# A change to a kernel

A Trainium2 kernel in raw Bass. Each change is traced through the code before it is run; then its result is given, and at the end why.

## The inputs

From the reference program:

~~~python
D_MODEL = 2048
BATCH = 1
SEQ = 256
DEPTH = 1
CTX_LEN = 256
GRID_W = 64
N_MOD = 6
HG_WIDTH = D_MODEL // 2
HG_DK = 128
HG_HEADS = HG_WIDTH // HG_DK
HG_DV = HG_WIDTH // HG_HEADS
HG_CHUNK = 64
HEAD_DIM = 128
ATT_WIDTH = D_MODEL // 2
ATT_HEADS = ATT_WIDTH // HEAD_DIM
ATT_KV_HEADS = ATT_HEADS // 4
ATT_GROUP = ATT_HEADS // ATT_KV_HEADS
KV_WIDTH = ATT_KV_HEADS * HEAD_DIM
WINDOW = 128
ATT_BLOCK = 128
ROPE_THETA = 10000.0
D_FF = 256 * ((8 * D_MODEL // 3 + 255) // 256)
CONV_W = 3
EPS = 1e-6
PROJ_SIZES = (HG_WIDTH, HG_WIDTH, HG_WIDTH, HG_WIDTH, HG_WIDTH, ATT_WIDTH, KV_WIDTH, KV_WIDTH, D_MODEL, D_MODEL)
PROJ_TOTAL = sum(PROJ_SIZES)
F32 = jnp.float32
DEPTH_2 = 2
CHUNK = 64
Q_BLOCK = 128
ROPE_THETA_2 = 500000.0
NORM_EPS = 1e-6
NEG_INF = -1e30
PLE_DIM = 256
A_HEADS = 6
A_Q_RANK = 384
A_KV_RANK = 256
A_NOPE = 128
A_ROPE = 64
A_V = 128
A_WIDTH = A_HEADS * A_V
B_HEADS = 5
B_WIDTH = B_HEADS * HEAD_DIM
IDX_HEADS = 8
IDX_DIM = 64
TOPK_MAX = 256
C_QK = 64
def setup_inputs(seed=0):
    out = dict(first_inputs(seed))
    for name, value in second_inputs(seed + 1).items():
        if name != "x":
            out[name + "_2"] = value
    return out
def setup_inputs(seed=0):
    import zlib
    import numpy as np
    out = dict(_drawn_inputs(seed))
    spreads = {}
    factors = {'b_ada': 3.333,
     'hgrn_lower_bounds': 8.0,
     'q_norm_g': 7.763,
     'k_norm_g': 8.0,
     'attn_sink': 8.0,
     'conv_b': 8.0,
     'norm_g_2': 4.572,
     'q_norm_g_2': 8.0,
     'kv_norm_g_2': 8.0,
     'lam_q1_2': 4.286,
     'lam_k1_2': 8.0,
     'lam_q2_2': 3.212,
     'lam_k2_2': 8.0,
     'subln_g_2': 8.0,
     'final_g_2': 2.789}
    for name, (base, spread) in spreads.items():
        noise = np.random.default_rng([zlib.crc32(name.encode()), seed]).standard_normal(out[name].shape)
        drawn = base * np.exp(spread * noise) if base else spread * noise
        out[name] = __import__('jax').numpy.asarray(drawn.astype(out[name].dtype))
    for name, factor in factors.items():
        out[name] = (out[name] * factor).astype(out[name].dtype)
    return out
~~~

## The kernel

This version passes the check below. Parts that the changes do not touch are left out, as marked.

~~~python
from contextlib import ExitStack
import numpy as np
import concourse.bass as bass
from concourse import mybir
F32 = mybir.dt.float32
F32R = mybir.dt.float32r
I32 = mybir.dt.int32
ALU = mybir.AluOpType
ACT = mybir.ActivationFunctionType
AX = mybir.AxisListType
P = 128
D = 2048
T = 256
NB = T // P
# ... lines 15 to 23 left out
HG, HEADS1, CHUNK = 1024, 8, 64
# ... lines 25 to 82 left out
def program(nc, stream, x, ctx, bounds, k1, k2, cols, rows, rows2, pos, p_t, w_idx, w_uq, w_ukv, w_ple, final_g,
            out):
    with ExitStack() as stack:
        def sem(name):
            return stack.enter_context(nc.semaphore(name))
# ... lines 88 to 124 left out
        bound = sb(over, "bound", [P, 2, 2 * HG])
        logf = sb(over, "logf", [P, NB, 2 * HG])
# ... lines 127 to 154 left out
        z_f = sb(over_f, "z_f", [P, NB, 3 * HG])
# ... lines 156 to 158 left out
        hg_tmp = sb(over, "hg_tmp", [P, HG])
# ... lines 160 to 181 left out
        aff2 = sb(over_y, "aff2", [P, 2, 2, T])
        over_y.close()
        ffn = sb(over, "ffn", [P, NB, D])
        ff_a = sb(over, "ff_a", [P, NB, NW])
        ff_u = sb(over, "ff_u", [P, NB, NW])
        ff_c = sb(over, "ff_c", [P, 4, T])
        ff_h = sb(over, "ff_h", [P, 4, T])
        ff_w = sb(over, "ff_w", [P, 16])
        over.close()
        over = ExitStack()
        angle = sb(over, "angle", [P, 4, NB, 56])
        lam_tmp = sb(over, "lam_tmp", [P, DEPTH_2 * 2, 64])
        over.close()
        mix_s = sb(stack, "mix_s", [P, 2, NK])
        mix_p = sb(stack, "mix_p", [P, 2, NK])
        mix_p2 = sb(stack, "mix_p2", [P, 2, NK])
        mix_pt = sb(stack, "mix_pt", [P, 3, P])
        twice = sb(stack, "twice", [P, NB, 2, 2, 64])
        twice_t = sb(stack, "twice_t", [P, 2, T])
        wi = sb(stack, "wi", [P, KT, HI])
        wi_part = sb(stack, "wi_part", [P, KT, 2 * HI], F32R)
        idx_t = sb(stack, "idx_t", [2 * HI, T])
        idx_w = sb(stack, "idx_w", [P, NB, HI])
        score = sb(stack, "score", [P, NK])
        best = sb(stack, "best", [P, NB, 8])
        pt = sb(stack, "pt", [P, 2, T])
        row2 = sb(stack, "row2", [P, ROWS2_W])
        pos_f = sb(stack, "pos_f", [P, NB])
        pos_i = sb(stack, "pos_i", [P, NB], I32)
        over = ExitStack()
        un = sb(over, "un", [P, NB, D])
        aff3 = sb(over, "aff3", [P, 2, 2, T])
        over.close()
        over = ExitStack()
        ple = sb(over, "ple", [P, 2, D])
        pg_sig = sb(over, "pg_sig", [P, 2, NB, NW])
        pg_tmp = sb(over, "pg_tmp", [P, 2, NB, NW])
        over.close()
        over = ExitStack()
        last_g = sb(over, "last_g", [P, D])
        last = sb(over, "last", [P, NB, D])
        over.close()
        z2 = sb(stack, "z2", [P, NB, Z2])
        def part1(name):
            return const1[:, K1[name][0]:K1[name][1]]
        def part2(name):
            return const2[:, K2[name][0]:K2[name][1]]
        def vec(name):
            return col[:, COLS[name][0]:COLS[name][1]]
        def each(name):
            return row[:, ROWS[name][0]:ROWS[name][1]]
        def wide(ap, n):
            return ap.unsqueeze(2).broadcast_to([P, ap.shape[1], n])
        def over_heads(ap, n):
            return ap.unsqueeze(1).broadcast_to([P, n, ap.shape[1]])
        def heads(ap, n):
            return ap.rearrange("p (h e) -> p h e", h=n)
        mix_pts = (mix_pt, heads(mix_p2[:, 0], 3))
        ident = part2("ident")
        causal = part2("causal")
        scan = [part1("scan")[:, n * P:(n + 1) * P] for n in range(6)]
        after = [part1("after")[:, n * P:(n + 1) * P] for n in range(2)]
        units = [(hf, d, bi, bi if d == 0 else 1 - bi) for hf in range(2) for d in range(2) for bi in range(NB)]
        sums = [(d, b, hf) for d in range(2) for b in range(NB) for hf in range(2)]
        scored = [(hd, b) for hd in range(HEADS1) for b in range(NB)]
        landed = [sem(f"landed{r}") for r in range(RING)]
        hi_ready = sem("hi_ready")
        split = sem("split")
        used = sem("used")
        acc_empty = [sem(f"acc_empty{s}") for s in range(2)]
        work_full = [sem(f"work_full{b}") for b in range(4)]
        work_empty = [sem(f"work_empty{b}") for b in range(4)]
        turn_hi = sem("turn_hi")
        ms_ready = sem("ms_ready")
        root_ready = sem("root_ready")
        sq_ready = sem("sq_ready")
        sq_used = sem("sq_used")
        const_in, x_here, row_in, const1_in = sem("const_in"), sem("x_here"), sem("row_in"), sem("const1_in")
        cols_full = [sem(f"cols_full{s}") for s in range(2)]
        cols_used = [sem(f"cols_used{s}") for s in range(2)]
# ... lines 262 to 268 stand in the diff
        qk_ready, att_neg, att_exp, att_prob, att_hi = (
            sem("qk_ready"), sem("att_neg"), sem("att_exp"), sem("att_prob"), sem("att_hi"))
        att_done, h_in = sem("att_done"), sem("h_in")
        y_ready, h_ready, normed_ready = sem("y_ready"), sem("h_ready"), sem("normed_ready")
        ff_conv, ff_silu, ff_mul, ff_hi, ff_lo = (
            sem("ff_conv"), sem("ff_silu"), sem("ff_mul"), sem("ff_hi"), sem("ff_lo"))
        rows2_in, angle_ready, lam_sum = sem("rows2_in"), sem("angle_ready"), sem("lam_sum")
        rope_ready, lam_exp = sem("rope_ready"), sem("lam_exp")
        uq_in, idx_in, ple_in, last_in, out_done = (
            sem("uq_in"), sem("idx_in"), sem("ple_in"), sem("last_in"), sem("out_done"))
        ffn_done, un_ready, idx_hi, idx_split = sem("ffn_done"), sem("un_ready"), sem("idx_hi"), sem("idx_split")
        c_scaled, c_turned, a_roped = sem("c_scaled"), sem("c_turned"), sem("a_roped")
        b_roped, idx_rel, mix_neg, mix_exp = sem("b_roped"), sem("idx_rel"), sem("mix_neg"), sem("mix_exp")
        pair_ready, gate_silu, mixed = sem("pair_ready"), sem("gate_silu"), sem("mixed")
        c_neg, c_exp = sem("c_neg"), sem("c_exp")
        turned_in, pg_done, last_ready = sem("turned_in"), sem("pg_done"), sem("last_ready")
        block = stack.enter_context(nc.Block())
        @block.sync
        def _(sp):
            def step(i):
                for j in range(UNIT):
                    src = stream[i * UNIT + j]
                    sp.wait_ge(split, i * UNIT + j + 1)
                    sp.dma_start(raw[:, j % RING].rearrange("p k n -> p (k n)"), src).then_inc(landed[j % RING], 16)
            repeat(sp, 0, STEPS, step)
        @block.gpsimd
        def _(pool):
            pool.dma_start(col[:], cols).then_inc(const_in, 16)
            pool.dma_start(const2[:], k2).then_inc(const_in, 16)
            pool.dma_start(x_in[:, 0], x).then_inc(x_here, 16)
            pool.dma_start(x_in[:, 1], ctx).then_inc(x_here, 16)
            pool.dma_start(row[:], rows.partition_broadcast(P)).then_inc(row_in, 16)
# ... lines 301 to 306 stand in the diff
            pool.dma_start(row2[:], rows2.partition_broadcast(P)).then_inc(rows2_in, 16)
            pool.dma_start(pos_i[:], pos).then_inc(rows2_in, 16)
            for l in range(DEPTH_2):
                if l:
                    pool.wait_ge(h_ready, 2 * l + 1)
                pool.dma_start(wi[:], w_idx[l]).then_inc(idx_in, 16)
                pool.dma_start(uq[:], w_uq[l]).then_inc(uq_in, 16)
                pool.dma_start(ukv[:], w_ukv[l]).then_inc(uq_in, 16)
                pool.wait_ge(turned_in, l + 1)
                pool.dma_start(ple[:], w_ple[l]).then_inc(ple_in, 16)
                pool.dma_start(pt[:], p_t[l]).then_inc(ple_in, 16)
            pool.wait_ge(pg_done, DEPTH_2 * 4)
            pool.dma_start(last_g[:], final_g.partition_broadcast(P)).then_inc(last_in, 16)
            pool.wait_ge(last_ready, 1)
            pool.dma_start(out, last[:]).then_inc(out_done, 16)
            pool.wait_ge(out_done, 16)
        @block.tensor
        def _(pe):
            at = Place()
            pe.sem_inc(used, RING)
            def transpose(to, of):
                return pe.transpose(to, of, ident)
            def begin(bank):
                pe.wait_ge(work_empty[bank], at.take(bank))
            def half_unit(hu, slot, hi, lo, kt, bank, start, stop, more=()):
                pe.wait_ge(split, hu + RING + 1)
                for kk in range(2):
                    for hi_, lo_, bank_ in ((hi, lo, bank), *more):
                        for b in range(NB):
                            to = acc[:, bank_ + b, :]
                            own = hi_[:, kt + kk, b * P:(b + 1) * P]
                            rest = lo_[:, kt + kk, b * P:(b + 1) * P]
                            pe.matmul(to, own, w_hi[:, slot, kk], start=start and kk == 0, stop=False)
                            pe.matmul(to, own, w_lo[:, slot, kk], start=False, stop=False)
                            mm = pe.matmul(to, rest, w_hi[:, slot, kk], start=False, stop=stop and kk == 1)
                mm.then_inc(used, 1)
            def product(hu, hi, lo, s, item, n=UNIT, kt=0, slot=0, behind=None):
                pe.wait_ge(acc_empty[s], 2 * item + 2)
                for j in range(n):
                    half_unit(hu + j, (slot + j) % RING, hi, lo, kt + 2 * j, 2 * s, j == 0, j == n - 1)
                    if behind:
                        behind(j)
            def pairs(n, hi, lo, behind=None, source=None, pieces=None):
                hu0, (n0, n1) = at.hu, at.items
                def pair(i, first=False):
                    for s, first_item in ((0, n0), (1, n1)):
                        def piece(j):
                            at_j = i * 2 * UNIT + s * UNIT + j
                            if at_j in pieces:
                                pieces[at_j]()
                        after_ = piece if pieces else None
                        if first and s == 0:
                            first_product(hu0, hi, lo, s, n0, source, after_)
                        else:
                            product(i * (2 * UNIT) + (hu0 + s * UNIT), hi, lo, s, i + first_item, behind=after_)
                        if behind:
                            behind(i, s)
                if source:
                    pair(0, True)
                if pieces:
                    for i in range(1 if source else 0, n):
                        pair(i)
                else:
                    repeat(pe, 1 if source else 0, n, pair)
                at.hu += n * 2 * UNIT
                at.items = [n0 + n, n1 + n]
            def ada_product(hu, s, item, js):
                for j in js:
                    if j == 0:
                        pe.wait_ge(acc_empty[s], item * 2 + 2)
                    pe.wait_ge(split, hu + (j + RING + 1))
                    for kk in range(2):
                        for w in (w_hi, w_lo):
                            mm = pe.matmul(acc[0:4, 2 * s, :], cond[:, 2 * j + kk, :], w[:, j % RING, kk],
                                           start=j + kk == 0 and w is w_hi,
                                           stop=j == UNIT - 1 and kk == 1 and w is w_lo)
                    mm.then_inc(used, 1)
            def ada_pick(s, item, turn_):
                pe.wait_ge(acc_empty[s], item * 2 + 4)
                pe.wait_ge(cols_used[s], turn_ + 1)
# ... lines 387 to 445 left out
            def log_sum(n):
                d, b, hf = sums[n]
                if n == 0:
                    pe.wait_ge(const1_in, 16)
                    pe.wait_ge(log_f, 1)
                begin(n % 4)
                cut = slice(d * HG + hf * NW, d * HG + (hf + 1) * NW)
# ... lines 453 to 456 left out
            def final_state(n):
# ... lines 458 to 460 left out
                for hh in range(4):
                    for b in range(NB):
                        at0 = hf * NW + hh * P
                        mm = pe.matmul(work[:, n, hh * P:(hh + 1) * P], z_f[:, b, d * HG + at0:d * HG + at0 + P],
                                       z_f[:, b, Z_V + at0:Z_V + at0 + P], start=b == 0, stop=b == NB - 1)
                mm.then_inc(work_full[n], 1)
            def decays():
                pe.wait_ge(log_f, 2)
                begin(3)
                for d in range(2):
                    for hd in range(HEADS1):
                        for b in range(NB):
                            o = (d * HEADS1 + hd) * 4 + 2 * b
                            mm = pe.matmul(work[:, 3, o:o + 2], logf[:, b, d * HG + hd * P:d * HG + (hd + 1) * P],
# ... lines 475 to 487 left out
            def scans(u):
                hf, d, bi, b = units[u]
                lf = logf[:, b, d * HG + hf * NW:d * HG + (hf + 1) * NW]
# ... lines 491 to 822 left out
        def _(act):
# ... lines 824 to 885 left out
                for kk in range(2):
                    k = 2 * g + kk
                    of = work[:, m % 4, kk * T:(kk + 1) * T]
                    if shift is None:
                        act.activation(tmp[:, m % 2, kk], of, ACT.Identity, scale=scale[:, k:k + 1])
                    else:
                        act.activation(tmp[:, m % 2, kk], of, ACT.Identity, scale=scale[:, k:k + 1], bias=shift(k))
                act.drain()
                copy(hi[:, 2 * g:2 * g + 2, :], tmp[:, m % 2]).then_inc(turn_hi, 1)
            def along(j, group, half=False):
                if half:
                    gs = range(RING, UNIT) if j == RING - 1 else ()
                else:
                    gs = range(RING) if j == RING - 1 else (j,) if RING <= j < UNIT else ()
                for g in gs:
                    group(g)
            def ahead():
                for j in range(RING):
                    high(at.hu, j)
            def root(n):
                act.wait_ge(ms_ready, at.norm())
                act.activation(rstd[:, 0:n], stat[:, 0:n], ACT.Sqrt).then_inc(root_ready, 1)
            def square_sums(sources, junk_):
                for n, src in enumerate(sources):
                    if n:
                        act.drain()
                    ins = act.activation(junk_(n), src, ACT.Square, accum_out=stat[:, n:n + 1])
                ins.then_inc(sq_ready, 1)
            act.wait_ge(const_in, 32)
            act.activation(cond_f[:], vec("cond").rearrange("p (k c) -> p k c", c=2), ACT.Silu).then_inc(cond_hi, 1)
            act.wait_ge(cond_hi, 1)
            copy(cond[:, :, 0:2], cond_f[:]).then_inc(cond_hi, 1)
            def row_squares(m):
                act.wait_ge(x_here, 32)
                if m:
                    act.drain()
                ins = act.activation(junk[:], x_in[:, m // NB, m % NB], ACT.Square, accum_out=stat[:, m:m + 1])
                if m == 2 * NB - 1:
                    ins.then_inc(sq_ready, 1)
            pieces = {17 + 2 * m: lambda m=m: row_squares(m) for m in range(2 * NB)}
            pieces[28] = lambda: root(2 * NB)
            ada(ADA_FIRST // 2, pieces)
            ahead()
            act.wait_ge(mod_ready, 1)
            def turned_both(m):
                n = m % 2
                turned_scaled(m // 2, m, (a1_hi, a2_hi)[n], aff, scale_col[:, n, :], lambda k: mod[:, k, n:n + 1])
            def along_both(j, group):
                for m in range(8) if j == RING - 1 else (2 * j, 2 * j + 1) if RING <= j < UNIT else ():
                    group(m)
            hu0, at.hu = at.hu, at.hu + SHARED_STEPS * UNIT
            def read_shared(i):
                item_done(i * UNIT + (hu0 + UNIT))
                copy(z[:, 0, bass.ds(i * NW, NW)], acc[:, 0, :]).then_inc(acc_empty[0], 1)
                if isinstance(i, int) and i == SHARED_STEPS - 1:
                    copy(z_kv[:, 0, :], acc[:, 2, :]).then_inc(acc_empty[1], 1)
                else:
                    copy(z_f[:, 0, bass.ds(i * NW, NW)], acc[:, 2, :]).then_inc(acc_empty[1], 1)
            def shared(i, first=False):
                for j in range(UNIT):
                    if not (first and j < RING):
                        high(i * UNIT + hu0, j)
                    if first:
                        along_both(j, turned_both)
                    if j == RING - 2 and not first:
                        read_shared(i - 1)
            shared(0, True)
            repeat(act, 1, SHARED_STEPS, shared)
            read_shared(SHARED_STEPS - 1)
            at.items = [m + SHARED_STEPS for m in at.items]
            def read_alone(i, s):
                copy(z[:, 0, bass.ds(i * (2 * NW) + (SHARED_STEPS + s) * NW, NW)], acc[:, 2 * s, :]
                     ).then_inc(acc_empty[s], 1)
            def all_read():
                for s in range(2):
                    act.wait_ge(acc_empty[s], 2 * at.items[s] + 2)
            def sigmoid_f(zz):
                all_read()
                act.activation(zz[:, :, 0:2 * HG], zz[:, :, 0:2 * HG], ACT.Sigmoid).then_inc(sig_f, 1)
            def bound_exps():
# ... lines 966 to 975 stand in the diff
                act.activation(o_fwd[:, n % 2].rearrange("p h e -> p (h e)"), work[:, n % 4, :], ACT.Exp
                               ).then_inc(work_empty[n % 4], 1)
            def log_x():
                act.activation(logf[:], z[:, :, 0:2 * HG], ACT.Ln).then_inc(log_f, 1)
            def state_out(n):
                full(n)
                copy(state0[:, 4 * n:4 * n + 4, :], heads(work[:, n, :], 4)).then_inc(work_empty[n], 1)
            def decay_exp():
                full(3)
                act.activation(decay[:].rearrange("p h c -> p (h c)"), work[:, 3, 0:64], ACT.Exp
                               ).then_inc(work_empty[3], 1)
            def queries_silu():
# ... lines 988 to 994 stand in the diff
            pairs(ALONE_PAIRS, read_alone, pieces=pieces)
            all_read()
            rest_hu = at.hu
            def rest(p):
                for j in range(RING):
                    high(rest_hu + p * RING, j)
            def rest_rows(n):
                mod_rows(rest_hu + (n + 1) * UNIT, n % 2)
            def flat(ap):
                return ap.rearrange("p h e -> p (h e)")
            def grow():
                full(0)
                act.activation(flat(grown[:, 0]), work[:, 0, :], ACT.Exp)
                act.activation(flat(grown[:, 1]), work[:, 0, :], ACT.Exp, scale=-1.0).then_inc(work_empty[0], 1)
                full(1)
                act.activation(flat(grown[:, 2]), work[:, 1, :], ACT.Exp).then_inc(work_empty[1], 1)
                full(2)
                act.activation(flat(grown[:, 3]), work[:, 2, :], ACT.Exp).then_inc(work_empty[2], 1)
            grow()
            for u, (hf, d, bi, b) in enumerate(units):
                for g in range(2):
                    full(g)
                    copy(flat(grown_t[:, g]), work[:, g, :]).then_inc(work_empty[g], 1)
                at.take(2)
                for _ in range(2 - bi):
                    at.take(3)
                if u:
                    rest_rows(u - 1)
                rest(2 * u)
                if u + 1 < len(units):
                    grow()
                rest(2 * u + 1)
                at.take(0)
                at.take(1)
                if d == 0:
                    act.wait_ge(work_full[1], at.uses[1])
                    copy(flat(o_fwd[:, b]), work[:, 1, :]).then_inc(work_empty[1], 1)
            rest(2 * len(units))
            rest_rows(len(units) - 1)
            act.activation(z[:, :, Z_G:Z_G + HG], z[:, :, Z_G:Z_G + HG], ACT.Silu).then_inc(g_silu, 1)
            for b in range(NB):
                act.wait_ge(sq_used, b + 1)
                act.activation(hg_tmp[:], z[:, b, Z_Q:Z_Q + HG], ACT.Square).then_inc(sq_ready, 1)
            root(NB * HEADS1)
            for g in range(HEADS1 // 2):
                turned(g, a2_hi)
            for n in range(2 * NB):
                act.wait_ge(sq_used, 3 + n)
                b = n % NB
                if n < NB:
                    act.activation(att_tmp[:], z[:, b, Z_AK:Z_AK + 10 * P], ACT.Square).then_inc(sq_ready, 1)
                else:
                    act.activation(att_tmp[:, 0:KV1 * P], z_kv[:, b, KV1 * P:2 * KV1 * P], ACT.Square
                                   ).then_inc(sq_ready, 1)
            root(NB * (10 + KV1))
            for g in range(5):
                full(g % 4)
                to = att_k[:, :, 0:T] if g == 0 else att_q[:, 2 * g - 2:2 * g, :]
                copy(to, work[:, g % 4, :].rearrange("p (k t) -> p k t", k=2)).then_inc(work_empty[g % 4], 1)
            full(1)
            copy(att_k[:, :, T:2 * T], work[:, 1, :].rearrange("p (k t) -> p k t", k=2)).then_inc(work_empty[1], 1)
            def att_softmax(n):
                hd, b = scored[n]
                act.wait_ge(att_neg, n + 1)
                act.activation(att_p[:, n % 2], att_s[:, n % 2], ACT.Exp, bias=neg[:, n % 2, 0:1],
                               accum_out=total[:, n % 2, 0:1])
                act.activation(total[:, n % 2, 1:2], each("sink")[:, hd:hd + 1], ACT.Exp,
                               bias=neg[:, n % 2, 0:1]).then_inc(att_exp, 1)
            act.wait_ge(row_in, 16)
            for n in range(2):
                att_softmax(n)
            for n, (hd, b) in enumerate(scored):
                at.take(2 + n % 2)
                full(0)
                copy(att_pt[:, :, b * P:(b + 1) * P], heads(work[:, 0, :], 4)).then_inc(work_empty[0], 1)
                if n + 2 < len(scored):
                    att_softmax(n + 2)
                if b == NB - 1:
                    full(1)
                    copy(a2_hi[:, KT // 2 + hd, :], work[:, 1, 0:T]).then_inc(att_hi, 1)
# ... lines 1075 to 1274 left out
        def _(dve):
# ... lines 1276 to 1283 left out
            def tt(to, a, op, b):
                return dve.tensor_tensor(to, a, b, op)
# ... lines 1286 to 1291 left out
            def told(sem_):
                dve.drain().then_inc(sem_, 1)
# ... lines 1294 to 1329 left out
            def ada_add(k, s, turn_):
                dve.wait_ge(cols_full[s], turn_ + 1)
                tt(mod[:, bass.ds(k, 4), :], acc[:, 2 * s + 1, 0:8].rearrange("p (k c) -> p k c", c=2), ALU.add,
# ... lines 1333 to 1348 left out
                dve.wait_ge(turn_hi, at.turns)
                at.take(m % 4)
                of = work[:, m % 4, :].rearrange("p (k t) -> p k t", k=2) if tmp is None else tmp[:, m % 2]
                ks = slice(2 * g, 2 * g + 2)
                tt(lo[:, ks, :], of, ALU.subtract, hi[:, ks, :].bitcast(F32)).then_inc(work_empty[m % 4], 1)
            def along(j, group, half=False):
                if half:
                    gs = range(RING, UNIT) if j == RING - 1 else ()
                else:
                    gs = range(RING) if j == RING - 1 else (j,) if RING <= j < UNIT else ()
                for g in gs:
                    group(g)
            def ahead():
                for j in range(RING):
                    low(at.hu, j)
            def inverse_root(n, width):
                ts(stat[:, 0:n], stat[:, 0:n], 1.0 / width, ALU.mult, EPS, ALU.add).then_inc(ms_ready, 1)
                dve.wait_ge(root_ready, at.norm())
                dve.reciprocal(rstd[:, 0:n], rstd[:, 0:n])
                dve.drain()
            def squared():
                squares[0] += 1
                dve.wait_ge(sq_ready, squares[0])
            dve.wait_ge(cond_hi, 2)
            tt(cond[:, :, 2:4], cond_f[:], ALU.subtract, cond[:, :, 0:2].bitcast(F32)).then_inc(cond_ready, 1)
            def row_roots():
                squared()
                inverse_root(2 * NB, D)
            def row_scaled(m):
                cut = x_in[:, m // NB, m % NB]
                ts(cut, cut, rstd[:, m:m + 1], ALU.mult).then_inc(x_normed, 1)
            pieces = {32 + 2 * m: lambda m=m: row_scaled(m) for m in range(2 * NB)}
            pieces[27] = row_roots
            ada(ADA_FIRST // 2, pieces)
            dve.drain()
            for n in range(2):
                stt(scale_col[:, n, :], mod[:, KT:2 * KT, n], 1.0, ALU.add, ALU.mult, vec("norm1"))
            told(mod_ready)
            ahead()
            def turned_both(m):
                turned_low(m // 2, (a1_lo, a2_lo)[m % 2], (a1_hi, a2_hi)[m % 2], aff, m)
            def along_both(j, group):
                for m in range(8) if j == RING - 1 else (2 * j, 2 * j + 1) if RING <= j < UNIT else ():
                    group(m)
            hu0, at.hu = at.hu, at.hu + SHARED_STEPS * UNIT
            def read_shared(i):
                item_done(i * UNIT + (hu0 + UNIT))
                dve.tensor_copy(z[:, 1, bass.ds(i * NW, NW)], acc[:, 1, :]).then_inc(acc_empty[0], 1)
                if isinstance(i, int) and i == SHARED_STEPS - 1:
                    dve.tensor_copy(z_kv[:, 1, :], acc[:, 3, :]).then_inc(acc_empty[1], 1)
                else:
                    dve.tensor_copy(z_f[:, 1, bass.ds(i * NW, NW)], acc[:, 3, :]).then_inc(acc_empty[1], 1)
            def shared(i, first=False):
                for j in range(UNIT):
                    if not (first and j < RING):
                        low(i * UNIT + hu0, j)
                    if first:
                        along_both(j, turned_both)
                    if j == RING - 2 and not first:
                        read_shared(i - 1)
            shared(0, True)
            repeat(dve, 1, SHARED_STEPS, shared)
            read_shared(SHARED_STEPS - 1)
            at.items = [m + SHARED_STEPS for m in at.items]
            def read_alone(i, s):
                dve.tensor_copy(z[:, 1, bass.ds(i * (2 * NW) + (SHARED_STEPS + s) * NW, NW)], acc[:, 2 * s + 1, :]
                                ).then_inc(acc_empty[s], 1)
            def bound_maxima():
                dve.wait_ge(bound_in, 16)
                tt(logf[:, 0], bound[:, 0], ALU.max, bound[:, 1])
                dve.drain()
                tt(bound[:, 0], bound[:, 0], ALU.subtract, logf[:, 0])
            def bound_less():
                tt(bound[:, 1], bound[:, 1], ALU.subtract, logf[:, 0])
                told(bound_max)
            def bound_sums():
                dve.wait_ge(bound_exp, 1)
                tt(logf[:, 0], bound[:, 0], ALU.add, bound[:, 1])
                dve.drain()
                dve.reciprocal(logf[:, 1], logf[:, 0])
# ... lines 1429 to 1448 stand in the diff
                ts(zz[:, :, 0:2 * HG], zz[:, :, 0:2 * HG], -1.0, ALU.mult, 1.0, ALU.add)
                dve.drain()
            def key_grown(n):
                d, b, hf = sums[n]
                read(n % 4)
# ... lines 1454 to 1461 stand in the diff
            for s in range(2):
                dve.wait_ge(acc_empty[s], 2 * at.items[s] + 2)
            for n in range(4):
                at.take(n)
            dve.wait_ge(q_silu, 1)
            read(3)
            rest_hu, rest_turn = at.hu, at.ada
            def rest(p):
                for j in range(RING):
                    low(rest_hu + p * RING, j)
            def rest_add(n):
                ada_add((ADA_FIRST + n) * 4, n % 2, rest_turn + n // 2)
            def grow(u):
                hf, d, bi, b = units[u]
                q_cut = heads(z[:, b, Z_Q + hf * NW:Z_Q + (hf + 1) * NW], 4)
                k_cut = heads(z[:, b, d * HG + hf * NW:d * HG + (hf + 1) * NW], 4)
                for g in range(3):
                    dve.wait_ge(work_empty[g], grow_use[g] + 1)
                for g, of in enumerate((q_cut, k_cut, q_cut, k_cut)):
                    ins = tt(grown[:, g], grown[:, g], ALU.mult, of)
                ins.then_inc(grown_ready, 1)
            grow_use = [at.take(g) for g in range(3)]
            grow(0)
            for u, (hf, d, bi, b) in enumerate(units):
                at.take(0)
                at.take(1)
                full(2)
                dve.tensor_copy(grown_t[:, 2], heads(work[:, 2, :], 4)).then_inc(work_empty[2], 1)
                hs = slice(d * HEADS1 + hf * 4, d * HEADS1 + hf * 4 + 4)
                before = state0[:, hs, :] if bi == 0 else state[:, 1]
                for n, c in enumerate(((0, 1) if d == 0 else (1, 0))[:2 - bi]):
                    tt(state[:, n], before, ALU.mult, wide(decay[:, hs, 2 * b + c], P))
                    dve.drain()
                    full(3)
                    tt(state[:, n], state[:, n], ALU.add, heads(work[:, 3, :], 4)).then_inc(work_empty[3], 1)
                    dve.drain()
                    before = state[:, 0]
                rest(2 * u)
                if u + 1 < len(units):
                    grow_use = [at.take(g) for g in range(3)]
                    grow(u + 1)
                if u:
                    rest_add(u - 1)
                full(0)
                dve.copy_predicated(intra[:, d], over_heads(scan[3 * d + 1], 4).bitcast(I32),
                                    heads(work[:, 0, :], 4)).then_inc(work_empty[0], 1)
                rest(2 * u + 1)
                at.take(1)
                if d == 1:
                    q_cut = heads(z[:, b, Z_Q + hf * NW:Z_Q + (hf + 1) * NW], 4)
                    dve.wait_ge(work_full[1], at.uses[1])
                    tt(q_cut, heads(work[:, 1, :], 4), ALU.add, o_fwd[:, b]).then_inc(work_empty[1], 1)
            rest(2 * len(units))
            told(sq_used)
            rest_add(len(units) - 1)
            for b in range(NB):
                squared()
                dve.tensor_reduce(stat[:, b * HEADS1:(b + 1) * HEADS1], heads(hg_tmp[:], HEADS1), AX.X, ALU.add
                                  ).then_inc(sq_used, 1)
            dve.drain()
            inverse_root(NB * HEADS1, P)
            dve.wait_ge(row_in, 16)
            o_cut = [z[:, b, Z_Q:Z_Q + HG] for b in range(NB)]
            for b in range(NB):
                tt(heads(o_cut[b], HEADS1), heads(o_cut[b], HEADS1), ALU.mult,
                   wide(rstd[:, b * HEADS1:(b + 1) * HEADS1], P))
            dve.drain()
            for b in range(NB):
                tt(heads(o_cut[b], HEADS1), heads(o_cut[b], HEADS1), ALU.mult, over_heads(each("hg_norm"), HEADS1))
            dve.drain()
            dve.wait_ge(g_silu, 1)
            for b in range(NB):
                ins = tt(o_cut[b], o_cut[b], ALU.mult, z[:, b, Z_G:Z_G + HG])
            ins.then_inc(rec_ready, 1)
            for g in range(HEADS1 // 2):
                turned_low(g, a2_lo, a2_hi)
            ts(neg_sink[:], each("sink"), -1.0, ALU.mult)
            rows_of = [(n % NB, n < NB, 10 if n < NB else KV1, n * 10 if n < NB else NB * 10 + (n - NB) * KV1)
                       for n in range(2 * NB)]
            for b, is_x, hn, s0 in rows_of:
                squared()
                dve.tensor_reduce(stat[:, s0:s0 + hn], heads(att_tmp[:, 0:hn * P], hn), AX.X, ALU.add)
                told(sq_used)
            inverse_root(NB * (10 + KV1), P)
            for b, is_x, hn, s0 in rows_of:
# ... lines 1547 to 1549 left out
                keys = heads(cut[:, 0:KV1 * P], KV1)
                tt(keys, keys, ALU.mult, over_heads(each("k_norm"), KV1))
                if is_x:
# ... lines 1553 to 1567 left out
                    tt(x2, x2, ALU.add, t1)
                    dve.drain()
            told(qk_ready)
            for bank in (0, 1, 2, 3, 0, 1):
                at.take(bank)
            def att_mask(n):
# ... lines 1574 to 1576 left out
                stt(to[:, 0:T], work[:, bank, 0:T], SCALE1, ALU.mult, ALU.add, part1("window")[:, b * T:(b + 1) * T])
# ... lines 1578 to 1582 left out
            def att_norm(n):
                dve.wait_ge(att_exp, n + 1)
                tt(norm[:, n % 2, 0:1], total[:, n % 2, 0:1], ALU.add, total[:, n % 2, 1:2])
# ... lines 1586 to 1610 left out
            told(att_done)
# ... lines 1612 to 1616 left out
            stt(scale_col[:, 2, :], mod[:, 4 * KT:5 * KT, 0], 1.0, ALU.add, ALU.mult, vec("norm2"))
            told(mod_ready)
# ... lines 1619 to 1621 left out
            def read_att(i):
# ... lines 1623 to 1625 left out
                tt(y[:, :, bass.ds(i * NW, NW)], part[:], ALU.add, sig[:, 1])
# ... lines 1627 to 1638 left out
            told(y_ready)
# ... lines 1640 to 1642 left out
            def read_out(i, s):
# ... lines 1644 to 1648 left out
                tt(h[:, :, cut], h[:, :, cut], ALU.add, part[:])
            pairs(2, read_out, lambda g: turned_low(g, a1_lo, a1_hi))
            told(h_ready)
# ... lines 1652 to 1661 left out
            def read_down(hu_end, n):
# ... lines 1663 to 1665 left out
                tt(cut, cut, ALU.add, acc[:, 2 * s:2 * s + 2, :]).then_inc(acc_empty[s], 2)
            def conv(i):
# ... lines 1668 to 1673 left out
                for q in range(4):
                    ts(ff_c[:, q], a(q, 0, T), ff_w[:, 4 * q + 1:4 * q + 2], ALU.mult, ff_w[:, 4 * q + 3:4 * q + 4],
                       ALU.add)
                dve.drain()
                for q in range(4):
                    stt(ff_c[:, q, 1:T], a(q, 0, T - 1), ff_w[:, 4 * q:4 * q + 1], ALU.mult, ALU.add, ff_c[:, q, 1:T])
                dve.drain()
                for q in range(4):
                    ins = stt(ff_c[:, q, 0:T - 1], a(q, 1, T), ff_w[:, 4 * q + 2:4 * q + 3], ALU.mult, ALU.add,
# ... lines 1683 to 1685 left out
                told(ff_conv)
            def hidden(i):
# ... lines 1688 to 1693 left out
                told(ff_mul)
# ... lines 1695 to 1731 left out
            for n in range(4):
# ... lines 1733 to 1738 left out
                tt(h[:, :, cut], h[:, :, cut], ALU.add, ffn[:, :, cut])
# ... lines 1740 to 1742 left out
            told(ffn_done)
            told(h_ready)
            ahead()
            lam_init = [0.8 - 0.6 * float(np.exp(-0.3 * l)) for l in range(DEPTH_2)]
            def prepare():
# ... lines 1748 to 1754 left out
                ts(turns, ang, 1.0 / (2.0 * np.pi), ALU.mult, MAGIC, ALU.add)
# ... lines 1756 to 1758 left out
                for m, part_ in enumerate(TWO_PI):
                    stt(turn_s, turns, -part_, ALU.mult, ALU.add, ang if m == 0 else turn_s)
                    dve.drain()
                ts(turn_c, turn_s, np.pi / 2, ALU.add)
# ... lines 1763 to 1765 left out
                tt(turn_c, turn_c, ALU.add, turns)
# ... lines 1767 to 1773 left out
                dve.tensor_reduce(lam[:, :, 0:2], lam_tmp[:].rearrange("p (l c) e -> p l c e", c=2), AX.X, ALU.add
# ... lines 1775 to 1781 left out
            def rotate(cut, n, half, b):
# ... lines 1783 to 1793 left out
                tt(x2, x2, ALU.add, t1)
                dve.drain()
            for l in range(DEPTH_2):
# ... lines 1797 to 1820 left out
                def latents_out():
# ... lines 1822 to 1828 left out
                    told(c_turned)
# ... lines 1830 to 1834 left out
                def rope_queries(b):
# ... lines 1836 to 1839 left out
                    if b:
                        told(a_roped)
# ... lines 1842 to 1864 left out
                told(b_roped)
# ... lines 1866 to 1873 left out
                def masked(n, scale, mask):
                    bank, to = 2 + n % 2, mix_s[:, n % 2]
                    full(bank)
                    stt(to, work[:, bank, 0:NK], scale, ALU.mult, ALU.add, mask).then_inc(work_empty[bank], 1)
# ... lines 1878 to 1910 left out
                for hd in range(HI):
                    read(hd % 4)
                    for b, (k0, k1_) in enumerate(KEYS):
# ... lines 1914 to 1916 left out
                        else:
                            ins = stt(score[:, k0:k1_], rel[:, hd % 2, k0:k1_], weight, ALU.mult, ALU.add,
# ... lines 1919 to 1921 left out
                tt(score[:], score[:], ALU.add, causal)
# ... lines 1923 to 1932 left out
                tt(score[:], score[:], ALU.add, causal)
# ... lines 1934 to 1938 left out
                def pair_masked(hd):
                    if hd:
                        dve.wait_ge(c_exp, l * HC + hd)
                    for e in range(2):
                        full(2 + e)
                        stt(mix_s[:, e], work[:, 2 + e, 0:NK], SCALE_C, ALU.mult, ALU.add, causal
# ... lines 1945 to 1952 left out
                for hd in range(HC):
# ... lines 1954 to 1963 left out
                    for b, (k0, k1_) in enumerate(KEYS):
                        ins = stt(probs[:, 0, k0:k1_], probs[:, 1, k0:k1_], weight[:, 1, b:b + 1], ALU.mult, ALU.add,
# ... lines 1966 to 1969 left out
                for b in range(NB):
                    squared()
                    dve.tensor_reduce(stat[:, b * HC:(b + 1) * HC],
                                      heads(mix_s[:].rearrange("p a n -> p (a n)")[:, 0:HC * P], HC), AX.X, ALU.add
# ... lines 1974 to 1986 left out
                told(mixed)
                def read_o(i, s):
                    cut = bass.ds(i * (2 * NW) + s * NW, NW)
                    tt(h[:, :, cut], h[:, :, cut], ALU.add, acc[:, 2 * s:2 * s + 2, :]).then_inc(acc_empty[s], 2)
                def turned_mixed(g):
                    turned_low(g, a2_lo, a2_hi)
                    if g == KT // 2 - 1:
                        told(turned_in)
                pairs(2, read_o, turned_mixed, half=True)
                told(h_ready)
                ahead()
                uses = [m + 2 for m in at.uses]
                def read_gate(i, s):
# ... lines 2000 to 2006 left out
                    tt(h[:, :, cut], h[:, :, cut], ALU.add, pg_tmp[:, s]).then_inc(pg_done, 1)
                pairs(2, read_gate, lambda g: turned_low(g, a1_lo, a1_hi))
                at.uses = [m + 2 for m in uses]
                told(h_ready)
# ... lines 2011 to 2017 left out
            told(last_ready)
# ... lines 2019 to 2056 left out
def kernel(**inputs):
# ... lines 2058 to 2094 left out
    arrays = {
        "stream": np.concatenate(flat), "x": tokens(a["x"][0]), "ctx": tokens(a["ctx"][0]),
        "bounds": a["hgrn_lower_bounds"].reshape(2, 2 * HG), "k1": k1, "k2": k2, "cols": cols, "rows": rows,
# ... lines 2098 to 2113 left out
~~~

## The check

Each version is built for the chip and then run in the instruction-level simulator with its race detector on. The run must end, and the outputs must be finite and agree with the reference within bounds. A version can fail by a data race, a semaphore race, a deadlock, NaN or inf, wrong values, a read of memory that it has not written, or a refusal by the build. The simulator fills memory that was never written with NaN and refuses most reads of bytes that still belong to an earlier tile. The race detector takes semaphore waits and drains, with what follows from them, as order. Queue order serves between TensorE's matmuls and transposes, except in the row-tile case below; on another engine it does not order a compute instruction's write after an earlier compute instruction's read, whatever the distance. It also counts as data races, when nothing orders them, two engines on one PSUM bank and 32-partition quadrant, reads included; two matmuls from different row tiles of one tiling mode into one bank and quadrant; and two Pool instructions in which different Q7 cores both read or both write the same 16 partitions, the cores being counted from each operand's start partition. A wait on an engine's compute instruction covers its earlier compute instructions. Most reads of SBUF or PSUM bytes last written under another tensor's name are refused, padding included.

## Change 1, to the kernel above

~~~diff
--- before.py
+++ after.py
@@ -262,7 +262,8 @@
         cond_hi, cond_ready = sem("cond_hi"), sem("cond_ready")
         mod_ready, x_normed = sem("mod_ready"), sem("x_normed")
         bound_in, bound_max, bound_exp = sem("bound_in"), sem("bound_max"), sem("bound_exp")
-        sig_f, f_ready, log_f = sem("sig_f"), sem("f_ready"), sem("log_f")
+        sig_f, f_ready, f_x_ready, log_f = sem("sig_f"), sem("f_ready"), sem("f_x_ready"), sem("log_f")
+        bounds_ready = sem("bounds_ready")
         k_grown = sem("k_grown")
         q_silu, g_silu = sem("q_silu"), sem("g_silu")
         grown_ready, rec_ready = sem("grown_ready"), sem("rec_ready")
@@ -301,6 +302,14 @@
             pool.dma_start(const1[:], k1).then_inc(const1_in, 16)
             pool.wait_ge(used, RING + UNIT * (ADA_FIRST + SHARED_STEPS))
             pool.dma_start(bound[:], bounds.partition_broadcast(P)).then_inc(bound_in, 16)
+            pool.wait_ge(bounds_ready, 1)
+            pool.wait_ge(sig_f, 2)
+            for b in range(NB):
+                pool.tensor_tensor(z[:, b, 0:2 * HG], z[:, b, 0:2 * HG], bound[:, 1], ALU.mult)
+            pool.drain()
+            for b in range(NB):
+                ins = pool.tensor_tensor(z[:, b, 0:2 * HG], z[:, b, 0:2 * HG], bound[:, 0], ALU.add)
+            ins.then_inc(f_x_ready, 1)
             pool.wait_ge(att_done, 1)
             pool.dma_start(h[:], x).then_inc(h_in, 16)
             pool.wait_ge(ffn_done, 1)
@@ -966,10 +975,10 @@
                 act.wait_ge(bound_max, 1)
                 act.activation(bound[:], bound[:], ACT.Exp).then_inc(bound_exp, 1)
             def log_ctx():
-                act.wait_ge(f_ready, 1)
+                act.wait_ge(f_ready, NB)
                 act.activation(logf[:], z_f[:, :, 0:2 * HG], ACT.Ln).then_inc(log_f, 1)
             def sum_exp(n):
-                act.wait_ge(f_ready, 2)
+                act.wait_ge(f_x_ready, 1)
                 if n >= 2:
                     act.wait_ge(k_grown, n - 1)
                 full(n % 4)
@@ -988,7 +997,7 @@
                 for s in range(2):
                     act.wait_ge(acc_empty[s], 2 * at.items[s] + 6)
                 act.activation(z[:, :, Z_Q:Z_Q + HG], z[:, :, Z_Q:Z_Q + HG], ACT.Silu).then_inc(q_silu, 1)
-            pieces = {0: lambda: sigmoid_f(z_f), 2: lambda: sigmoid_f(z), 9: bound_exps, 21: log_ctx, 39: log_x,
+            pieces = {0: lambda: sigmoid_f(z_f), 2: lambda: sigmoid_f(z), 9: bound_exps, 24: log_ctx, 39: log_x,
                       46: decay_exp, 47: queries_silu}
             pieces.update({30 + n: lambda n=n: sum_exp(n) for n in range(len(sums))})
             pieces.update({42 + n: lambda n=n: state_out(n) for n in range(4)})
@@ -1429,20 +1438,18 @@
             def bounds_out():
                 dve.drain()
                 tt(bound[:, 0], bound[:, 0], ALU.mult, logf[:, 1])
-                dve.drain()
+                told(bounds_ready)
                 ts(bound[:, 1], bound[:, 0], -1.0, ALU.mult, 1.0, ALU.add)
                 dve.drain()
-            def forget_scaled(n, zz):
-                dve.wait_ge(sig_f, n + 1)
-                for b in range(NB):
-                    tt(zz[:, b, 0:2 * HG], zz[:, b, 0:2 * HG], ALU.mult, bound[:, 1])
-            def forget_out(zz):
-                dve.drain()
-                for b in range(NB):
-                    ins = tt(zz[:, b, 0:2 * HG], zz[:, b, 0:2 * HG], ALU.add, bound[:, 0])
-                ins.then_inc(f_ready, 1)
+            def forget_scaled(b):
+                dve.wait_ge(sig_f, 1)
+                tt(z_f[:, b, 0:2 * HG], z_f[:, b, 0:2 * HG], ALU.mult, bound[:, 1])
+            def forget_out(b):
+                dve.drain()
+                tt(z_f[:, b, 0:2 * HG], z_f[:, b, 0:2 * HG], ALU.add, bound[:, 0]).then_inc(f_ready, 1)
             def keys(n, zz):
                 if n == 0:
+                    dve.wait_ge(f_x_ready, 1)
                     dve.drain()
                     dve.memset(intra[:], 0.0)
                 dve.wait_ge(log_f, n + 1)
@@ -1454,8 +1461,8 @@
                 cut = z_f[:, b, d * HG + hf * NW:d * HG + (hf + 1) * NW]
                 tt(cut, cut, ALU.mult, o_fwd[:, n % 2].rearrange("p h e -> p (h e)")).then_inc(k_grown, 1)
             pieces = {5: bound_maxima, 8: bound_less, 11: bound_sums, 14: bounds_out,
-                      17: lambda: forget_scaled(0, z_f), 20: lambda: forget_out(z_f),
-                      23: lambda: forget_scaled(1, z), 26: lambda: forget_out(z), 29: lambda: keys(0, z_f),
+                      17: lambda: forget_scaled(0), 19: lambda: forget_scaled(1), 21: lambda: forget_out(0),
+                      23: lambda: forget_out(1), 29: lambda: keys(0, z_f),
                       44: lambda: keys(1, z)}
             pieces.update({31 + n: lambda n=n: key_grown(n) for n in range(len(sums))})
             pairs(ALONE_PAIRS, read_alone, pieces=pieces)
~~~

### Trace

1. Hunks in order.
 - Semaphores: `f_x_ready` and `bounds_ready` are new.
 - Pool queue: after the `bound` DMA it waits on `bounds_ready` and `sig_f`, then runs two multiplies by `bound[:, 1]`, a drain and two adds of `bound[:, 0]` on `z[:, b, 0:2 * HG]`, and increments `f_x_ready`.
 - ACT: `log_ctx` waits for `f_ready` at NB, `sum_exp` waits for `f_x_ready` at 1, and the `log_ctx` piece moves from 21 to 24.
 - DVE `bounds_out`: the drain between the two `bound` writes becomes `told(bounds_ready)`.
 - DVE `forget_scaled` and `forget_out` now work on `z_f` only, one `b` at a time; `keys(0, ...)` gains a wait on `f_x_ready`.
 - DVE pieces: 17, 19, 21, 23 replace 17, 20, 23, 26.

2. Semaphore values. `f_ready` is incremented once per `forget_out(b)`, and NB = 256 / 128 = 2, so it ends at 2. The only printed waiter left is `log_ctx` with NB. `f_x_ready` goes from 0 to 1 at the last Pool add, and both printed waits ask for 1. `bounds_ready` goes from 0 to 1 through `told`, and Pool asks for 1. `sig_f` reaches 1 at ACT piece 0 and 2 at piece 2; Pool asks for 2, and DVE now asks only for 1. Each is raised by one engine, so no wait can be met by another engine's increment.

3. Legality of the Pool instructions. `z` and `bound` are read as SBUF tensors, Pool touches no PSUM here, and mult and add over fp32 elements are ordinary elementwise work, which the Trainium skill's GPSIMD page describes as slower than on VectorE but possible. Shapes: `z[:, b, 0:2048]` is [128, 2048] and `bound[:, 1]` is [128, 2048]. Every operand covers the 128 partitions from the first, so core k serves partitions 16k to 16k+15 in each instruction and no two cores meet on one group. `pool.drain()` stands between the multiplies and the adds, which closes the read after write on `z`.

4. Completion of the Pool adds. Only the second add carries `then_inc(f_x_ready, 1)`. Is the b = 0 add covered? The check's rule says that a wait on an engine's compute instruction covers its earlier compute instructions, so yes.

5. Pool's inputs in `z`. Which writes feed it? `sigmoid_f(z)` writes `zz[:, :, 0:2 * HG]` on ACT and increments `sig_f` to 2, and Pool waits for 2. Concurrent `read_alone` copies write columns from `(SHARED_STEPS + s) * NW` on, outside the first 2048 if SHARED_STEPS is at least 4 at NW = 512. Its definition is left out, but `z_f` has 3 * HG columns and takes the shared items, all but the last, in pieces of NW, which needs 6 items plus the last. The columns are separate.

6. Pool's inputs in `bound`. The order on DVE inside `bounds_out` is now:
 - drain;
 - `tt(bound[:, 0], bound[:, 0], ALU.mult, logf[:, 1])`;
 - `told(bounds_ready)`, which is `dve.drain().then_inc(sem_, 1)`;
 - `ts(bound[:, 1], bound[:, 0], -1.0, ALU.mult, 1.0, ALU.add)`;
 - `dve.drain()`, with no increment.
 So `bounds_ready` becomes 1 when `bound[:, 0]` has landed and before the `ts` that writes `bound[:, 1]` has been issued. Does any other wait in Pool place the multiply after that `ts`? Pool's queue has `pool.wait_ge(bounds_ready, 1)`, `pool.wait_ge(sig_f, 2)` and then directly `pool.tensor_tensor(z[:, b, 0:2 * HG], z[:, b, 0:2 * HG], bound[:, 1], ALU.mult)`.

7. Could `sig_f` carry the order? Its second increment is ACT piece 2. ACT's `bound_exps` is piece 9 and raises `bound_exp`, which DVE's `bound_sums` (piece 11) needs before `bounds_out` at piece 14. ACT's sigmoid on `z` is therefore upstream of the `ts`, and cannot follow it. No increment anywhere stands between the `ts` and Pool's multiply: the next DVE increment after the `ts` that concerns this chain is `f_ready` in `forget_out`, which Pool does not wait for.

8. What happens in time. With `bounds_ready` at 1 and `sig_f` long at 2, Pool starts the b = 0 multiply while DVE starts the `ts`. `bound[:, 1]` still holds the exponential from `act.activation(bound[:], bound[:], ACT.Exp)`, or a mixture. The engines are unsynchronised except through semaphores, as the Trainium skill's architecture overview states. The pair (DVE write of `bound[:, 1]`, Pool read of `bound[:, 1]`) is unordered on every schedule. Values would probably also be wrong, as the multiplier is an unnormalised exponential rather than 1 minus the bound.

9. The remaining places, briefly. DVE's own users of `bound[:, 1]`, `forget_scaled(0)` at 17 and `forget_scaled(1)` at 19, come after the closing `dve.drain()` of `bounds_out`. `forget_out(0)` at 21 drains first, so both multiplies have landed, and `forget_out(1)` drains again. `log_ctx` waits for both.

10. Reuse of memory by others. Does `dve.memset(intra[:], 0.0)` or ACT's write of `o_fwd` strike bytes that Pool still reads? Their places are left out, but `keys(0, ...)` waits on `f_x_ready` before the memset, and `sum_exp` waits on it before writing `o_fwd`, so either way Pool has finished with `bound`. `log_x` at ACT piece 39 reads `z` after the `sum_exp` pieces from 30 on, so its order behind Pool is inherited. `keys(1, z)` waits for `log_f` at 2, which is after `log_x`, which covers DVE's write to `z`.

11. Deadlock. Pool needs only DVE piece 14 and ACT piece 2; neither depends on Pool beyond `bound_in`, which is issued before. DVE at 29 and ACT at 30 wait for Pool, which has nothing further to wait for. The later `pool.wait_ge(att_done, 1)` stands after the increment. No cycle appears.

12. Weighing. Counts, legality, columns and the hand-over of `z` back to ACT and DVE hold. The early `told(bounds_ready)` does not: it announces `bound[:, 0]` alone, while Pool's first instruction takes `bound[:, 1]`. This is certain on every schedule and is met at Pool's first multiply, well ahead of any comparison of outputs, so the wrong values rank behind it. The forecast is a data race reported on `bound`.

Verdict before the run: it fails with a data race (chance of passing: 3 in 100).

### Result

The version failed with a data race.

~~~text
RaceCondition: Single-core race (core 0)
READ(bound) without proper synchronization with prior op WRITE(bound) which is DVE instruction #190, but this READ is only synchronized with DVE instructions through #189.
Prior Instruction I-14442 : DVE TensorScalarPtr out=[dt.float32@bound_set+2048:[[4096, 128], [1, 2048]]] in=[dt.float32@bound_set:[[4096, 128], [1, 2048]], -1, 1] op0=AluOpType.mult reverse0=False op1=AluOpType.add reverse1=False apply_transpose=False is_tensor_scalar_addr=False is_scalar_tensor_tensor=False is_tensor_tensor_scan=False negate_second_output=False 
Current Instruction I-137 :  PL TensorTensor wait:S[sig_f]>=2 out=[dt.float32@z_set:[[13312, 128], [1, 2048]]] in=[dt.float32@z_set:[[13312, 128], [1, 2048]], dt.float32@bound_set+2048:[[4096, 128], [1, 2048]]] op=AluOpType.mult 
~~~

## Trying a fix

Step 6 found this: Pool's I-137, waiting on `sig_f`>=2, reads `bound_set+2048`, which is `bound[:, 1]`; `bounds_ready` covers DVE only through #189, whereas the `ts` I-14442 is #190. The increment must follow that write, so it moves to the closing drain.

~~~diff
--- before.py
+++ after.py
@@ -1439,7 +1439,7 @@
                 dve.drain()
                 tt(bound[:, 0], bound[:, 0], ALU.mult, logf[:, 1])
+                dve.drain()
+                ts(bound[:, 1], bound[:, 0], -1.0, ALU.mult, 1.0, ALU.add)
                 told(bounds_ready)
-                ts(bound[:, 1], bound[:, 0], -1.0, ALU.mult, 1.0, ALU.add)
-                dve.drain()
             def forget_scaled(b):
                 dve.wait_ge(sig_f, 1)
~~~

The increment now rides on the drain after both writes of `bound`, and the plain drain still separates them on DVE. `bounds_ready` still reaches 1 once, so no wait changes its count and no cycle is added. The remaining risk is a fault behind the first: left-out placements that let other tensors share bytes with `bound`, or a left-out user of `z`. The printed waits on `f_x_ready` and `f_ready` appear to cover these, so a pass is likely. Chance of passing: 90 in 100.

The patched version passed the check.

The run confirms that the increment behind both writes of `bound` clears the race and that no second fault lay behind it in the simulator; the patched version was not run on a chip. The patch cures the fault. Pool still does the work on `z`, and gives up only a start before `bound[:, 1]` has landed. The increment could also sit on the `ts` itself. The forecast's "appear to cover these" rested partly on left-out placements.

## Why change 1 failed

The deciding rule, that engines are ordered only by semaphores, is stated by the Trainium skill's architecture overview, which calls unsynchronised access to the same memory a real hazard. Before the change DVE both wrote and read `bound[:, 1]`, and its closing `dve.drain()` was enough. A chip could be harmed: Pool could multiply by the old exponentials from `act.activation(bound[:], bound[:], ACT.Exp)` (not run).

The trace in hindsight. The forecast was right. Steps 6 and 7 decided it. Step 10's order holds as well: `keys(1, z)` overwrites `z[:, :, 0:2 * HG]` only after `log_f` reaches 2, so `log_x` has read it, and `log_x` itself follows Pool's adds through `f_x_ready`. Step 5 inferred six shared items before the last from the width of `z_f`, since `SHARED_STEPS` and `NW` are left out. Step 10 likewise lacks the placement of `intra` and `o_fwd`. Step 11 names `bound_in` as the only thing that ACT and DVE need from Pool. The printed waits of ACT on `const_in` and `x_here` need Pool's DMAs too, but those are issued before the new waits, so its conclusion stands. The patched version, which differs from the failing one only in `bounds_out`, settles for the simulator the doubts in steps 5, 10 and 11.

To carry over. When work moves to another engine behind a new semaphore, list every slice that the moved instructions read, and check for each that a wait in front of the read counts an increment ordered after the write whose value it needs, or, where the new engine itself made that write, that a wait or an explicit drain stands between. An increment after the first of several writes to a buffer announces only what has landed by then.
